# A change to a kernel

A Trainium2 kernel in raw Bass. Each change is traced through the code before it is run; then its result is given, and at the end why.

## The inputs

From the reference program:

~~~python
D_MODEL = 1024
BATCH = 1
SEQ = 256
DEPTH = 1
DEC_BATCH = 8
DEC_SEQ = 4
PAST_LEN = 2048
PAGE_SIZE = 128
N_META = 16
EPS = 1e-6
NEG_INF = -1e30
A_HEADS = 8
A_KV_HEADS = 2
A_HEAD_DIM = 64
A_GROUP = A_HEADS // A_KV_HEADS
WINDOW = 128
ATTN_BLOCK = 128
ROPE_THETA = 500000.0
ROPE_DIM = A_HEAD_DIM // 4
META_PAD = ATTN_BLOCK - N_META
B_HEADS = 4
B_KEY_DIM = 64
B_VAL_DIM = 128
GATE_RANK = 16
GATE_NORMALIZER = 16.0
GLA_CHUNK = 64
PEER_HEADS = 8
PEER_KEYS = 128
PEER_EXPERTS = PEER_KEYS * PEER_KEYS
PEER_QDIM = 128
PEER_HALF = PEER_QDIM // 2
PEER_TOPK = 16
PEER_BLOCK = 256
A_Q_WIDTH = A_HEADS * A_HEAD_DIM
A_KV_WIDTH = A_KV_HEADS * A_HEAD_DIM
B_QK_WIDTH = B_HEADS * B_KEY_DIM
B_V_WIDTH = B_HEADS * B_VAL_DIM
PROJ_SIZES = (A_Q_WIDTH, A_KV_WIDTH, A_KV_WIDTH, B_QK_WIDTH, B_QK_WIDTH, B_V_WIDTH, B_V_WIDTH, GATE_RANK, D_MODEL, D_MODEL)
PROJ_COLS = sum(PROJ_SIZES)
kernel_name = 'hybrid_swa_gla_peer_step'
_drawn_inputs = setup_inputs
def setup_inputs(seed: int = 0) -> dict:
    key = jax.random.key(seed)
    ks = jax.random.split(key, 21)
    def nrm(k, shape, scale):
        return jax.random.normal(k, shape, jnp.float32) * scale
    return {
        'x_prompt': nrm(ks[0], (BATCH, SEQ, D_MODEL), 1.0),
        'x_sample': nrm(ks[1], (DEC_BATCH, DEC_SEQ, D_MODEL), 1.0),
        'cache_k_window': nrm(ks[2], (DEPTH, DEC_BATCH, WINDOW, A_KV_HEADS, A_HEAD_DIM), 1.0),
        'cache_v_window': nrm(ks[3], (DEPTH, DEC_BATCH, WINDOW, A_KV_HEADS, A_HEAD_DIM), 1.0),
        'state_gla': nrm(ks[4], (DEPTH, DEC_BATCH, B_HEADS, B_KEY_DIM, B_VAL_DIM), 0.5),
        'meta_tokens': nrm(ks[5], (N_META, D_MODEL), 1.0),
        'g_norm_mix': 1.0 + nrm(ks[6], (DEPTH, D_MODEL), 0.05),
        'w_in': nrm(ks[7], (DEPTH, D_MODEL, PROJ_COLS), D_MODEL ** -0.5),
        'w_gate_up': nrm(ks[8], (DEPTH, GATE_RANK, B_QK_WIDTH), GATE_RANK ** -0.5),
        'b_gate': nrm(ks[9], (DEPTH, B_QK_WIDTH), 0.1),
        'attn_sinks': nrm(ks[10], (DEPTH, A_HEADS), 0.5),
        'g_gla_norm': 1.0 + nrm(ks[11], (DEPTH, B_VAL_DIM), 0.05),
        'w_branch_a': nrm(ks[12], (DEPTH, A_Q_WIDTH, D_MODEL), A_Q_WIDTH ** -0.5),
        'w_branch_b': nrm(ks[13], (DEPTH, B_V_WIDTH, D_MODEL), B_V_WIDTH ** -0.5),
        'w_out': nrm(ks[14], (DEPTH, D_MODEL, D_MODEL), D_MODEL ** -0.5),
        'g_norm_ffn': 1.0 + nrm(ks[15], (DEPTH, D_MODEL), 0.05),
        'w_peer_q': nrm(ks[16], (DEPTH, D_MODEL, PEER_HEADS * PEER_QDIM), D_MODEL ** -0.5),
        'peer_sub_keys': nrm(ks[17], (DEPTH, PEER_HEADS, 2, PEER_KEYS, PEER_HALF), PEER_HALF ** -0.5),
        'peer_u': nrm(ks[18], (DEPTH, PEER_EXPERTS, D_MODEL), D_MODEL ** -0.5),
        'peer_v': nrm(ks[19], (DEPTH, PEER_EXPERTS, D_MODEL), PEER_HEADS ** -0.5),
        'g_norm_final': 1.0 + nrm(ks[20], (D_MODEL,), 0.05),
    }
def setup_inputs(seed=0):
    import zlib
    import numpy as np
    out = dict(_drawn_inputs(seed))
    spreads = {}
    factors = {'attn_sinks': 8.0}
    for name, (base, spread) in spreads.items():
        noise = np.random.default_rng([zlib.crc32(name.encode()), seed]).standard_normal(out[name].shape)
        drawn = base * np.exp(spread * noise) if base else spread * noise
        out[name] = __import__('jax').numpy.asarray(drawn.astype(out[name].dtype))
    for name, factor in factors.items():
        out[name] = (out[name] * factor).astype(out[name].dtype)
    return out
~~~

## The kernel

This version passes the check below. Parts that the changes do not touch are left out, as marked.

~~~python
from contextlib import ExitStack
import numpy as np
import concourse.bass as bass
from concourse import mybir
F32 = mybir.dt.float32
F32R = mybir.dt.float32r
I32 = mybir.dt.int32
U32 = mybir.dt.uint32
ALU = mybir.AluOpType
ACT = mybir.ActivationFunctionType
AX_X = mybir.AxisListType.X
P = 128
D = 1024
KT = D // P
SEQ, META, DEC_B, DEC_T = 256, 16, 8, 4
SAMP = DEC_B * DEC_T
PAST, META_PAD, WINDOW = 2048, 112, 128
AH, AKV, AD = 8, 2, 64
# ... lines 19 to 21 left out
BH, BK, BV = 4, 64, 128
# ... lines 23 to 26 left out
EPS = 1e-6
# ... lines 28 to 30 left out
A, B, C = 0, 1, 2
COL = (0, 128, 256)
ROWS = (128, 128, SAMP + META)
# ... lines 34 to 36 left out
AB = 256
TILES = (A, B, C)
ORDER = (C, A, B)
Q0, K0, QB0, KB0, VB0, GB0, LR0, GA0, GR0 = 0, 512, 768, 1024, 1280, 1792, 2304, 2320, 3344
CST = dict(ident=128, cos=3 * ROPE, sin=3 * ROPE // 2, mask_a=176, mask_b=256, mask_s=320, gla=128, gla_s=SAMP,
           reset=NT, hsel=AH, batch=DEC_B * SAMP, batch_rows=DEC_B, iota=TOPK, rowsel=8, gcol=16, slots=4 * 32,
           quad=128)
# ... lines 44 to 91 left out
def psum_jobs():
    jobs = [("gvecT", "v")]
# ... lines 94 to 106 left out
             ("ga3", "a")]
    jobs += [(f"pTB.{i}", "a") for i in range(4)] + [("ga4", "a"), ("pvB", "a")]
# ... lines 109 to 118 stand in the diff
AT = {name: i for i, (name, _) in enumerate(JOBS)}
DRAINS = {k: [n for n, e in JOBS if e == k] for k in "vax"}
# ... lines 121 to 128 left out
GROUPS = 32
N_UNITS = 9
TILE_OF = (C, A, A, A, A, B, B, B, B)
NQ = N_UNITS * GROUPS
SUM_BANK = {C: 4, A: 6, B: 4}
# ... lines 134 to 142 left out
    return i // 2, i % 2
# ... lines 144 to 150 stand in the diff
    if n == 1:
# ... lines 152 to 170 stand in the diff
WORK_ORDINAL = {n: i + 1 for e in "va" for i, n in enumerate(WORK_DRAINS[e])}
def work_from(q):
    return [w[0] for w in WORK if w[2] == q]
def work_until(e, q):
    return [w[0] for w in WORK if w[1] == e and w[3] == q]
def hybrid_step(nc, x_prompt, x_sample, cache_k, cache_v, state_gla, meta_tokens, g_mix, w_in, w_gate_up, b_gate,
                sinks, g_gla, w_a, w_b, w_out, g_ffn, w_pq, sub_keys, peer_uv, g_final, cst_in,
                y_prompt, y_sample, nk_prompt, nv_prompt, ns_prompt, nk_sample, nv_sample, ns_sample):
    with ExitStack() as ctx:
# ... lines 180 to 188 left out
        def sem(name):
            return ctx.enter_context(nc.semaphore(name))
        ps = ctx.enter_context(nc.psum_tensor("ps", [P, 8, 512], F32))
        (cst, x, hT, gvec, gT, stat, xqc, gq, gfq, cstat, fst, keys), at = place(
            SB_BASE, ("cst", [P, CST_COLS]), ("x", [P, 2, D]), ("hT", [P, KT, NT]), ("gvec", [19, P]), ("gT", [P, 19]),
            ("stat", [P, 4, 4]), ("xqc", [P, 256]), ("gq", [P, 256]), ("gfq", [P, 256]),
            ("cstat", [P, 4]), ("fst", [P, 3, 4, 4]), ("keys", [P, PH, P]))
        (junk,), _ = place(at - 4096, ("junk", [P, 4, 256]))
# ... lines 197 to 211 left out
        (osq,), _ = place(h_at, ("osq", [P, 2 * BH, BV]))
        (ropet,), _ = place(h_at - 1280, ("ropet", [P, 10, 2 * ROPE]))
        (ats, kTs, sinkb, sinkr, sinkt, soft, softs, gate, yb, ybq, s0, st, vb, ke, vblk, eb, oss, _, lrT, wgu), end = place(
            at, ("ats", [SAMP, BH, SAMP]), ("kTs", [P, SAMP]), ("sinkb", [P, AH]), ("sinkr", [P, 1]),
            ("sinkt", [P, AH]), ("soft", [P, 6, AH]), ("softs", [P, 6, 2]), ("gate", [P, BH, NO]), ("yb", [P, 2, 512]),
            ("ybq", [P, BV]), ("s0", [P, 2, DEC_B, BV]), ("st", [P, 5, 2, BV]), ("vb", [P, 3, 512]),
            ("ke", [P, 3, 2, P]), ("vblk", [SAMP, DEC_B, BV]), ("eb", [P, 2, NT]), ("oss", [P, 3, 4, BH]),
            ("spent", [P, 2, NT]), ("lrT", [RANK, NT]), ("wgu", [RANK, 256]))
        marks = {}
        for name, shape in (("ats", 512), ("small", 128 + 32 * 3 + 192 + 64), ("gate", 4608), ("yb", 4608), ("s0", 8192),
                            ("st", 5120), ("vb", 6144), ("ke", 3072), ("vblk", 4096), ("eb", 2432), ("oss", 192),
                            ("mq", 2432), ("lrT", 1216), ("wgu", 1024)):
# ... lines 224 to 229 left out
        (sgq,), _ = place(marks["lrT"], ("sgq", [P, 2, 256]))
# ... lines 231 to 233 left out
        (sgb,), _ = place(marks["gate"], ("sgb", [P, KT, AB]))
# ... lines 235 to 257 left out
        (h2, hla), _ = place(t_at[1], ("h2", [P, 2, D]), ("hla", [P, 2, D], F32R))
        (gffn,), _ = place(yat_at, ("gffn", [P, D]))
        hl = (hla, hlb)
# ... lines 261 to 267 stand in the diff
        ident = C_("ident")
        x_in = [sem(f"x_in{t}") for t in TILES]
        ident_landed, cst_landed = sem("ident_landed"), sem("cst_landed")
        gains_landed = sem("gains_landed")
        small_landed = sem("small_landed")
        cache_landed = sem("cache_landed")
        unit_landed = [sem(f"unit_landed{s}") for s in range(7)]
        quarters_landed, keys_landed, e8_landed, gffn_landed = (sem(k) for k in ("quarters_landed", "keys_landed",
# ... lines 276 to 303 stand in the diff
        fv_ready, w_exp, routed = sem("fv_ready"), sem("w_exp"), sem("routed")
        listed, weights_listed = sem("listed"), sem("weights_listed")
        work_filled = sem("work_filled")
        work_drained = {"v": sem("work_drained_v"), "a": sem("work_drained_a")}
        spread, dotted, gelu_done, factored, wz_ready, combined = (sem(k) for k in (
# ... lines 309 to 315 stand in the diff
            return ps[:, AT[job] % 8, :]
        def release(ins, job):
            ins.then_inc(drained[DRAINER[job]], 1)
        def need(eng, *names):
            for name in names:
                eng.wait_ge(drained[DRAINER[name]], ORDINAL[name])
        def work_bank(job):
            return ps[:, WORK[WORK_AT[job]][4], :]
        def work_take(eng, job):
            eng.wait_ge(work_filled, WORK_AT[job] + 1)
            return work_bank(job)
        def work_release(ins, job):
            ins.then_inc(work_drained[WORK[WORK_AT[job]][1]], 1)
        def work_need(eng, job):
            eng.wait_ge(work_drained[WORK[WORK_AT[job]][1]], WORK_ORDINAL[job])
# ... lines 331 to 358 left out
        def _(sp):
# ... lines 360 to 367 left out
            for unit, i, last in UNITS:
# ... lines 369 to 378 left out
                if unit == "ga0":
                    sp.wait_ge(roped, 3)
                    need(sp, "kv0", "kv1", "kv2")
                    for c0, prompt, sample in ((512, nk_prompt, nk_sample), (640, nv_prompt, nv_sample)):
                        sp.dma_start(prompt[0, 0].rearrange("s g d -> s (g d)"),
                                     qkv[:, B, c0:c0 + P]).then_inc(mixer_out, 16)
                        sp.dma_start(sample[0, :, WINDOW - DEC_T:WINDOW].rearrange("b t g d -> b t (g d)"),
                                     qkv[0:SAMP, C, c0:c0 + P]).then_inc(mixer_out, 16)
                if unit == "gb":
                    for c in range(4):
                        cols, lanes = slice(256 * c, 256 * c + 256), slice(32 * c, 32 * c + 32)
# ... lines 390 to 397 left out
                if unit == "wq1":
                    sp.wait_ge(states_ready, 4 * 5)
# ... lines 400 to 403 left out
                    for p in range(2):
                        sp.dma_start(ns_sample[0, :, 2 * p:2 * p + 2].rearrange("b h d e -> (h d) b e"),
                                     s0[:, p]).then_inc(mixer_out, 16)
# ... lines 407 to 423 stand in the diff
        def _(pool):
# ... lines 425 to 427 left out
            for dst, src in ((wgu[:, :], w_gate_up[0]),
                             (sinkb[:, :], sinks[0:1, :].broadcast_to([P, AH]))):
                pool.dma_start(dst, src).then_inc(small_landed, 16)
            for dst, src in ((kc[:, :, :], cache_k[0].rearrange("b s g d -> s b (g d)")),
# ... lines 432 to 434 left out
                pool.dma_start(dst, src).then_inc(cache_landed, 16)
# ... lines 436 to 492 left out
        def _(pe):
# ... lines 494 to 578 left out
            def second_gate(mt):
                unit_ready(pe, f"gr{mt // 4}")
                cols_of(f"gr{mt // 4}", f"gr{mt}", (mt % 4) * P, P, AB)
# ... lines 582 to 704 left out
            for h in range(BH):
                lanes = slice(SAMP * h, SAMP * h + SAMP)
                pe.matmul(bank[lanes, 0:BV], ats[:, h, :], vb[0:SAMP, C, h * BV:h * BV + BV], start=True, stop=False)
            for b in range(DEC_B):
                for h in range(BH):
                    lanes = slice(SAMP * h, SAMP * h + SAMP)
# ... lines 711 to 726 left out
            def read_states(t):
# ... lines 728 to 730 left out
                for h in range(BH):
                    cols = slice(h * BV, h * BV + BV)
# ... lines 733 to 757 left out
            pe.wait_ge(c_ssq, 1)
# ... lines 759 to 763 left out
            pe.wait_ge(c_normed, 1)
# ... lines 765 to 776 left out
            for i in range(2):
                bank = open_(f"kk{i}").rearrange("p (h n) -> p h n", h=4)
# ... lines 779 to 784 stand in the diff
            for b in range(2):
                for c in range(4):
# ... lines 787 to 793 stand in the diff
                for k in range(4):
                    ins = pe.matmul(bank[:, 16 * k:16 * k + 16], lists[:, k].rearrange("p i k -> p (i k)"), C_("gcol"),
# ... lines 796 to 821 left out
            def spread_rows(k):
                q = SPREADS[k]
                t, g = TILE_OF[q // GROUPS], pick_of(q)[0]
                rows, v = (hlc[:, :], g % 4) if t == C else (hl[t][:, g // 8, :], g % 8)
# ... lines 826 to 829 left out
                for n in range(2):
                    cols = slice(512 * n, 512 * n + 512)
# ... lines 832 to 836 left out
            def combine(q):
# ... lines 838 to 840 left out
                part = 0 if t == C else g // 4
# ... lines 842 to 863 left out
            def turn_rows(out, t, half):
                pe.wait_ge(rows_normed, 4 + t)
# ... lines 866 to 870 left out
            def work(job):
                i, bank = WORK_AT[job], WORK[WORK_AT[job]][4]
                for earlier in WORK[i - 1::-1] if i else ():
                    if earlier[4] == bank:
                        work_need(pe, earlier[0])
                        break
                out, n = work_bank(job), int(job[-1])
                if job.startswith("za"):
                    ins = branch(out[:, 0:AB], "wa", n, yaT)
                elif job.startswith("zb"):
                    ins = branch(out[:, 0:AB], "wb", n, ybT)
                elif job[0:2] in ("wA", "wB"):
                    pe.wait_ge(merged, KT)
                    ins = out_quarter(out, "AB".index(job[1]), n)
                elif job[0:2] in ("hA", "hB"):
                    ins = turn_rows(out, "AB".index(job[1]), n)
                elif job.startswith("pq"):
                    ins = head_queries(out, n)
                elif job.startswith("ps"):
                    work_need(pe, f"pq{n}")
                    ins = head_scores(out, n)
# ... lines 892 to 910 stand in the diff
                assert DRAINS["a"][a_at[0]] == job, (job, DRAINS["a"][a_at[0]])
                a_at[0] += 1
                return take(act, job)
# ... lines 914 to 935 stand in the diff
            for j in range(AG):
                copy(qT[:, j, :], drains(f"qc{j}")[:, 0:NT], f"qc{j}")
# ... lines 938 to 941 left out
            for h in range(BH):
                copy(vbT[:, h, :], drains(f"vbT{h}")[:, 0:NT], f"vbT{h}")
            act.wait_ge(ld_abs, 1)
            act.activation(bcum[:, :, :], kt[:, :, :], ACT.Exp, scale=-1.0).then_inc(a_step, 1)
            act.wait_ge(a_step, 1)
            act.activation(bcum[:, :, :], bcum[:, :, :], ACT.Ln, bias=1.0).then_inc(ld_log, 1)
            act.wait_ge(b_ready, 1)
            act.activation(eb[:, :, :], bcum[:, :, :], ACT.Exp).then_inc(b_exp, 1)
            act.activation(kt[:, :, :], bcum[:, :, :], ACT.Exp, scale=-1.0).then_inc(b_exp, 1)
# ... lines 951 to 956 left out
            for h in range(BH):
                bank = take(act, f"gb{h}")
                act.activation(gate[:, h, :], bank[:, 0:NO], ACT.Sigmoid).then_inc(gate_sig, 1)
# ... lines 960 to 962 left out
            def probs(i, width):
                act.wait_ge(max_ready, i + 1)
                for h in range(AH):
                    act.activation(sm[:, h, 0:width], sm[:, h, 0:width], ACT.Exp, bias=soft[:, 1, h:h + 1],
                                   accum_out=soft[:, 3, h:h + 1])
# ... lines 968 to 992 left out
            for grp in range(2):
                act.activation(pss[:, grp, :], pss[:, grp, :], ACT.Exp, bias=softs[:, 1, grp:grp + 1],
                               accum_out=softs[:, 3, grp:grp + 1])
# ... lines 996 to 1002 left out
            for t in ORDER:
                job, r = f"keT{t}", ROWS[t]
                bank = drains(job).rearrange("p (c d) -> p c d", c=4)
# ... lines 1006 to 1015 stand in the diff
            for t in (A, B):
                bank = take(act, f"o{t}")
# ... lines 1018 to 1038 stand in the diff
                for c in range(4):
                    ins = act.activation(hlc[64 * half:64 * half + 32, 256 * c:256 * c + 256],
                                         part[32 * c:32 * c + 32, :].bitcast(F32), ACT.Copy)
            ins.then_inc(h2_split, 1)
            def list_exp(n):
                act.wait_ge(fv_ready, n + 1)
# ... lines 1045 to 1060 stand in the diff
                at = 16 * w + g
                act.wait_ge(dotted, q + 1)
                if q >= NS:
                    act.wait_ge(combined, q - NS + 1)
# ... lines 1065 to 1069 left out
                               ).then_inc(factored, 1)
                act.wait_ge(factored, q + 1)
# ... lines 1072 to 1078 stand in the diff
                    work_release(act.activation(out, bank.rearrange("p (k r) -> p k r", k=4), ACT.Copy), job)
                elif job.startswith("pq"):
                    if n > 1:
                        act.wait_ge(work_filled, WORK_AT[f"ps{n - 1}"] + 1)
# ... lines 1083 to 1088 left out
            def quarter_rows(t, part):
                if part == 0:
                    act.wait_ge(h2_split, 2 + t)
                for c in range(4):
                    ins = act.activation(xq[t][32 * c:32 * c + 32, part, :],
                                         x[32 * part:32 * part + 32, t, 256 * c:256 * c + 256], ACT.Copy)
# ... lines 1095 to 1110 stand in the diff
                    keep_work(job)
# ... lines 1112 to 1129 stand in the diff
            def link(ins):
                links[0] += 1
                ins.then_inc(v_step, 1)
                dve.wait_ge(v_step, links[0])
            def drains(job):
                assert DRAINS["v"][v_at[0]] == job, (job, DRAINS["v"][v_at[0]])
                v_at[0] += 1
# ... lines 1137 to 1162 stand in the diff
                r = ROWS[t]
# ... lines 1164 to 1175 left out
                dve.tensor_tensor(heads[:, :, half:ROPE], ropet[0:r, :, half:ROPE],
                                  ropet[0:r, :, ROPE + half:2 * ROPE], ALU.add).then_inc(roped, 1)
# ... lines 1178 to 1221 left out
            for p in range(2):
                job = f"qb{p}"
                bank = drains(job)
                for hh in range(2):
                    lanes = slice(hh * BK, hh * BK + BK)
# ... lines 1227 to 1252 left out
            for g in range(AKV):
                lanes = slice(g * AD, g * AD + AD)
# ... lines 1255 to 1295 left out
            for grp in range(2):
                job = f"soT{grp}"
                bank = drains(job)
                for g in range(AKV):
                    lanes = slice(g * AD, g * AD + AD)
# ... lines 1301 to 1317 left out
            for n in range(5):
# ... lines 1319 to 1322 left out
                for p in range(2):
                    for hh in range(2):
                        lanes = slice(hh * BK, hh * BK + BK)
# ... lines 1326 to 1335 left out
                release(ins, job)
                need(dve, job)
# ... lines 1338 to 1345 stand in the diff
            for p in range(2):
# ... lines 1347 to 1361 left out
            dve.tensor_tensor(mq[:, :], mq[:, :], sgq[:, 1, :], ALU.add).then_inc(c_merged, 1)
            dve.wait_ge(decayed, 1)
            def sample_state(m):
                lanes = slice((m % 2) * BK, (m % 2) * BK + BK)
                for i in range(2):
                    job = f"us{m}.{i}"
                    bank = drains(job).rearrange("p (b e) -> p b e", b=4)
                    part = s0[lanes, m // 2, 4 * i:4 * i + 4, :]
                    release(dve.tensor_tensor(part, part, bank[lanes], ALU.add), job)
# ... lines 1371 to 1379 stand in the diff
                release(dve.tensor_tensor(rows, bank.rearrange("r (h e) -> r h e", h=BH),
                                          oss[:, t, 3, :].unsqueeze(2).broadcast_to([P, BH, BV]), ALU.mult), job)
            def gate_read(t):
                job, cols = f"ybT{t}", slice(COL[t], COL[t] + P)
                bank = drains(job).rearrange("p (j r) -> p j r", j=BH)
                release(dve.tensor_tensor(ybT[:, :, cols], bank, gate[:, :, cols], ALU.mult), job)
# ... lines 1386 to 1395 left out
            release(dve.tensor_tensor(xqc[:, :], xqc[:, :], bank[:, 0:256], ALU.add), job)
# ... lines 1397 to 1414 stand in the diff
            bank = drains(job)[:, 0:256].rearrange("p (m c r) -> p c m r", m=2, c=4)
            release(dve.tensor_copy(htc[:, :, :].rearrange("p (c m) r -> p c m r", m=2), bank), job)
            dve.wait_ge(zeroed, 9)
            for i in range(2):
# ... lines 1419 to 1422 left out
                release(ins, job)
# ... lines 1424 to 1437 stand in the diff
                dve.scalar_tensor_tensor(out=h2[:, t, :], in0=x[:, t, :], scalar=stat[:, t, 3:4], in1=gffn[:, :],
                                         op0=ALU.mult, op1=ALU.mult).then_inc(rows_normed, 1)
# ... lines 1440 to 1529 left out
            release(ins, "list0")
# ... lines 1531 to 1537 stand in the diff
                    release(merge(drains(job), side, m), job)
                need(dve, job)
                merge_end(m)
            def dot(q):
# ... lines 1542 to 1545 left out
                rows = ps[:, half:half + 2, :]
                u = uv[slot_of(q)][:, 0:D].rearrange("p (a b) -> p a b", a=2)
                dve.tensor_tensor_reduce(u, rows, u, 1.0, 0.0, ALU.mult, ALU.add, dots[:, s:s + 1]).then_inc(dotted, 1)
            def drain_work(job, q):
# ... lines 1550 to 1555 left out
                elif job[0] == "w":
                    t = "AB".index(job[1])
                    part = x[:, t, 256 * n:256 * n + 256]
                    work_release(dve.tensor_tensor(part, part, bank[:, 0:256], ALU.add), job)
                    if n == 3:
                        work_need(dve, job)
                        dve.engine_nop().then_inc(x2_ready, 1)
                elif job[0] == "l":
# ... lines 1564 to 1571 stand in the diff
                    if 0 in steps:
                        work_need(dve, f"ps{n}")
# ... lines 1574 to 1602 stand in the diff
                ins.then_inc(y_ready, 1)
            def low_rows(t):
                dve.wait_ge(h2_high, 2 * t + 2)
                dve.tensor_tensor(hl[t][64:P, 0, :], h2[0:64, t, :], hl[t][0:64, 0, :].bitcast(F32), ALU.subtract)
                dve.tensor_tensor(hl[t][0:64, 1, :], h2[64:P, t, :], hl[t][64:P, 1, :].bitcast(F32), ALU.subtract
# ... lines 1608 to 1634 stand in the diff
_OUTS = [(1, SEQ, D), (DEC_B, DEC_T, D), (1, 1, WINDOW, AKV, AD), (1, 1, WINDOW, AKV, AD), (1, 1, BH, BK, BV),
# ... lines 1636 to 1648 left out
    for i, shape in enumerate(_OUTS):
# ... lines 1650 to 1653 left out
~~~

## The check

Each version is built for the chip and then run in the instruction-level simulator with its race detector on. The run must end, and the outputs must be finite and agree with the reference within bounds. A version can fail by a data race, a semaphore race, a deadlock, NaN or inf, wrong values, a read of memory that it has not written, or a refusal by the build. The simulator fills memory that was never written with NaN and refuses most reads of bytes that still belong to an earlier tile. The race detector takes semaphore waits and drains, with what follows from them, as order. Queue order serves between TensorE's matmuls and transposes, except in the row-tile case below; on another engine it does not order a compute instruction's write after an earlier compute instruction's read, whatever the distance. It also counts as data races, when nothing orders them, two engines on one PSUM bank and 32-partition quadrant, reads included; two matmuls from different row tiles of one tiling mode into one bank and quadrant; and two Pool instructions in which different Q7 cores both read or both write the same 16 partitions, the cores being counted from each operand's start partition. A wait on an engine's compute instruction covers its earlier compute instructions. Most reads of SBUF or PSUM bytes last written under another tensor's name are refused, padding included.

## Change 1, to the kernel above

~~~diff
--- before.py
+++ after.py
@@ -109,10 +109,10 @@
     jobs += [(f"keT{t}", "a") for t in ORDER] + [(f"AT{t}", "v") for t in ORDER] + [("ga5", "a")]
     jobs += [(f"up{n}", "v") for n in range(5)] + [("ga6", "a"), ("ga7", "a"), ("o2", "v"), ("cgr", "a"), ("ybT2", "v")]
     jobs += [("cza", "v"), ("czb", "v"), ("us0.0", "v"), ("us0.1", "v"), ("o0", "v"), ("mTq", "v"), ("us1.0", "v"),
-             ("us1.1", "v"), ("o1", "v"), ("woC", "v"), ("us2.0", "v"), ("us2.1", "v"), ("sqC", "v"), ("ybT0", "v"),
+             ("us1.1", "v"), ("o1", "v"), ("woC", "v"), ("us2.0", "v"), ("us2.1", "v"), ("sqC", "a"), ("ybT0", "v"),
              ("us3.0", "v"), ("us3.1", "v"), ("ybT1", "v"), ("hTC", "v"), ("gr0", "a"), ("pqC", "a"), ("pqTC", "a"),
-             ("kk0", "v"), ("kk1", "v"), ("psC", "a")]
-    jobs += [(f"gr{m}", "a") for m in range(1, 6)] + [("list0", "x"), ("gr6", "a"), ("gr7", "a"), ("za0", "v"),
+             ("kk0", "v"), ("kk1", "v"), ("gr1", "a"), ("psC", "a")]
+    jobs += [(f"gr{m}", "a") for m in range(2, 6)] + [("list0", "x"), ("gr6", "a"), ("gr7", "a"), ("za0", "v"),
                                                       ("zb0", "v")]
     return jobs
 JOBS = psum_jobs()
@@ -144,7 +144,10 @@
 SHARED = [8 if TILE_OF[q // GROUPS] == C else 2 for q in range(NQ)]
 SPREADS = [q for q in range(NQ) if q % GROUPS % SHARED[q] == 0]
 SPREAD_OF = [sum(p <= q for p in SPREADS) - 1 for q in range(NQ)]
-FIRST_ROUTE = {15: (0, 1), 16: (2, 3), 17: (4, 5), 18: (6, 7), 19: (8, 9), 20: (10,), 21: (11, 12), 22: (13,)}
+FIRST_ROUTE = {11: (0, 1), 12: (2, 3), 13: (4, 5), 14: (6,), 15: (7,), 16: (8,), 17: (9,), 18: (10,), 19: (11,),
+               20: (12,), 21: (13,)}
+FINALS = [(C, (0,)), (A, (0, 1, 2, 3)), (B, (0,)), (B, (1,)), (B, (2,)), (B, (3,))]
+FULL_AT = [GROUPS, 5 * GROUPS, NQ - 24, NQ - 16, NQ - 8, NQ]
 def route_at(n):
     return 38 + 16 * (n - 2)
 def steps_at(n, q):
@@ -152,19 +155,19 @@
         return FIRST_ROUTE.get(q, ())
     return (q - route_at(n),) if 0 <= q - route_at(n) < 14 else ()
 WORK = []
-for _m in range(1, KT):
-    WORK += [(f"za{_m}", "v", _m - 1, _m, 5 + (2 * _m) % 3), (f"zb{_m}", "v", _m - 1, _m, 5 + (2 * _m + 1) % 3)]
-WORK += [("wA0", "v", 7, 8, 6), ("wA1", "v", 7, 8, 7), ("wA2", "v", 8, 9, 5), ("wA3", "v", 8, 9, 6),
-         ("wB0", "v", 9, 10, 7), ("wB1", "v", 10, 11, 5), ("wB2", "v", 11, 12, 6), ("hA0", "a", 12, 12, 7),
-         ("hA1", "a", 12, 12, 5), ("pq1", "a", 13, 13, 6), ("ps1", "a", 14, 14, 7), ("wB3", "v", 15, 16, 5),
-         ("list1", "v", 23, 23, 6), ("hB0", "a", 30, 30, 5), ("hB1", "a", 31, 31, 5), ("pq2", "a", 33, 34, 5),
-         ("ps2", "a", 35, 36, 5), ("fq0", "v", 36, 37, 4)]
+for _i, _z in enumerate([f"za{_m}" for _m in range(1, KT)] + [f"zb{_m}" for _m in range(1, KT)]):
+    WORK += [(_z, "v", _i // 2 - 1, _i // 2, 5 + _i % 3)]
+WORK += [("wA0", "v", 6, 7, 7), ("wA1", "v", 6, 7, 5), ("wA2", "v", 7, 8, 6), ("wA3", "v", 7, 8, 7),
+         ("wB0", "v", 8, 9, 5), ("wB1", "v", 8, 10, 6), ("hA0", "a", 9, 9, 7), ("hA1", "a", 9, 9, 5),
+         ("pq1", "a", 10, 10, 7), ("ps1", "a", 10, 10, 5), ("wB2", "v", 10, 12, 6), ("wB3", "v", 12, 14, 7),
+         ("list1", "v", 22, 22, 6), ("hB0", "a", 30, 30, 5), ("hB1", "a", 31, 31, 5), ("pq2", "a", 33, 34, 5),
+         ("ps2", "a", 35, 36, 5), ("fq0", "a", 36, 37, 4)]
 for _n in range(2, N_UNITS):
     if _n > 2:
         WORK += [(f"pq{_n}", "a", route_at(_n) - 8, route_at(_n) - 7, 5), (f"ps{_n}", "a", route_at(_n) - 4,
                                                                         route_at(_n) - 3, 4)]
     WORK += [(f"list{_n}", "v", route_at(_n) + 14, route_at(_n) + 15, 5)]
-WORK += [("fq1", "v", 5 * GROUPS + 5, 5 * GROUPS + 5, 6), ("fq2", "v", NQ, NQ, 0)]
+WORK += [(f"fq{_i}", "a", FULL_AT[_i] + 4, FULL_AT[_i] + 5, 6) for _i in range(1, 5)] + [("fq5", "a", NQ, NQ, 6)]
 WORK.sort(key=lambda w: w[2])
 WORK_AT = {w[0]: i for i, w in enumerate(WORK)}
 WORK_DRAINS = {e: [w[0] for w in WORK if w[1] == e] for e in "va"}
@@ -261,7 +264,7 @@
         uv = (uv0, uv1, uv2, uv3, uv4, uv5, uv6, uv7)
         xq = (h2[:, 0, :].rearrange("p (q e) -> p q e", q=4), h2[:, 1, :].rearrange("p (q e) -> p q e", q=4),
               xqc[:, :].rearrange("p (q e) -> p q e", q=1))
-        QUARTERS = (4, 4, 1)
+        eps = stat[:, 3, 0:1]
         def C_(name):
             at, w = CST_AT[name]
             return cst[:, at:at + w]
@@ -276,28 +279,27 @@
                                                                                 "e8_landed", "gffn_landed"))
         mixer_out = sem("mixer_out")
         cache_copied = sem("cache_copied")
-        y_out = [sem(f"y_out{i}") for i in range(3)]
+        y_out = [sem(f"y_out{i}") for i in range(len(FINALS))]
         uv_landed = [sem(f"uv_landed{s}") for s in range(NS)]
         filled = sem("bank_filled")
         drained = {"v": sem("bank_drained_v"), "a": sem("bank_drained_a"), "x": sem("list_drained")}
         v_step = sem("v_step")
         a_step = sem("a_step")
         zeroed = sem("zeroed")
-        ssq_done, mean_done, root_done, rows_normed = (sem(k) for k in ("ssq_done", "mean_done", "root_done",
+        eps_ready, ssq_done, root_done, rows_normed = (sem(k) for k in ("eps_ready", "ssq_done", "root_done",
                                                                         "rows_normed"))
         roped = sem("roped")
         ld_abs, ld_log, b_ready, b_exp, last_ready, ket_exp = (sem(k) for k in ("ld_abs", "ld_log", "b_ready",
                                                                                 "b_exp", "last_ready", "ket_exp"))
-        gate_sig, first_gate_ready, second_gate_ready = sem("gate_sig"), sem("first_gate_ready"), sem("second_gate_ready")
+        gate_sig, first_gate_ready = sem("gate_sig"), sem("first_gate_ready")
         max_ready, probs_ready, scaled = sem("max_ready"), sem("probs_ready"), sem("scaled")
         qs_ready, smax_ready, sprobs_ready = sem("qs_ready"), sem("smax_ready"), sem("sprobs_ready")
         states_ready = sem("states_ready")
-        o_squared, o_mean, o_root = sem("o_squared"), sem("o_mean"), sem("o_root")
+        o_squared, o_root = sem("o_squared"), sem("o_root")
         qsz_ready, vblk_ready, sstate_ready = sem("qsz_ready"), sem("vblk_ready"), sem("sstate_ready")
         merged, c_merged, decayed = sem("merged"), sem("c_merged"), sem("decayed")
         x2_ready = sem("x2_ready")
-        c_ssq, c_mean, c_root, c_normed, c_high, c_low = (sem(k) for k in ("c_ssq", "c_mean", "c_root", "c_normed",
-                                                                           "c_high", "c_low"))
+        c_ssq, c_normed, c_high, c_low = (sem(k) for k in ("c_ssq", "c_normed", "c_high", "c_low"))
         h2_high, h2_split = sem("h2_high"), sem("h2_split")
         e8_ready = sem("e8_ready")
         kbd_ready = sem("kbd_ready")
@@ -309,7 +311,7 @@
             "spread", "dotted", "gelu_done", "factored", "wz_ready", "combined"))
         xq_ready, acc_read = sem("xq_ready"), sem("acc_read")
         pool_turn = sem("pool_turn")
-        fin_ssq, fin_mean, fin_root, y_ready = (sem(k) for k in ("fin_ssq", "fin_mean", "fin_root", "y_ready"))
+        fin_ssq, y_ready = sem("fin_ssq"), sem("y_ready")
         N_SMALL_IN, N_CACHE_IN, N_MIX_OUT = 2, 4, 8
         def take(eng, job):
             eng.wait_ge(filled, AT[job] + 1)
@@ -407,17 +409,16 @@
                     sp.wait_ge(filled, AT["kk1"] + 1)
                     sp.dma_start(e8raw, cst_in[:, CST_COLS:CST_COLS + E8_COLS]).then_inc(e8_landed, 16)
             sp.dma_start(gffn[:, :], g_ffn[0:1, :].broadcast_to([P, D])).then_inc(gffn_landed, 16)
-            for i, t in enumerate(ORDER):
+            for i, (t, parts) in enumerate(FINALS):
                 sp.wait_ge(y_ready, i + 1)
+                n, p0 = len(parts), parts[0]
+                rows = y_sample.rearrange("b t d -> (b t) d") if t == C else y_prompt[0, 128 * t + 32 * p0:128 * t + 32 * (p0 + n)]
                 for c in range(4):
                     cols, lanes = slice(256 * c, 256 * c + 256), slice(32 * c, 32 * c + 32)
-                    if t == C:
-                        dst = y_sample.rearrange("b t d -> (b t) d")[:, cols].rearrange("(q r) e -> r q e", q=1)
-                    else:
-                        dst = y_prompt[0, 128 * t:128 * t + 128, cols].rearrange("(q r) e -> r q e", q=4)
-                    sp.dma_start(dst, xq[t][lanes]).then_inc(y_out[i], 16)
+                    sp.dma_start(rows[:, cols].rearrange("(q r) e -> r q e", q=n), xq[t][lanes, p0:p0 + n]
+                                 ).then_inc(y_out[i], 16)
             sp.wait_ge(mixer_out, 16 * N_MIX_OUT)
-            for i in range(3):
+            for i in range(len(FINALS)):
                 sp.wait_ge(y_out[i], 16 * 4)
             sp.wait_ge(cache_copied, 16 * 2)
         @block.gpsimd
@@ -779,6 +780,7 @@
                 for h in range(4):
                     ins = pe.transpose(bank[:, h, :], keys[:, 4 * i + h, :], ident)
                 close(ins)
+            second_gate(1)
             bank = open_("psC")
             need(pe, "pqTC")
             pe.wait_ge(kbd_ready, 1)
@@ -787,7 +789,7 @@
                     ins = pe.matmul(bank[32 * c:32 * c + 32, 256 * b:256 * b + 256], qpc[:, b, 32 * c:32 * c + 32],
                                     kbd[:, 2 * c + b, :], start=True, stop=True)
             close(ins)
-            for mt in range(1, 6):
+            for mt in range(2, 6):
                 second_gate(mt)
             def spread_lists(bank, n):
                 pe.wait_ge(routed, n + 1)
@@ -892,19 +894,21 @@
                 elif job.startswith("list"):
                     ins = spread_lists(out, n)
                 else:
-                    t = ORDER[n]
-                    pe.wait_ge(acc_read, n + 1)
+                    t, parts = FINALS[n]
                     pe.wait_ge(fin_ssq, n + 1)
-                    ins = pe.matmul(out[:, 0:QUARTERS[t]], C_("quad"), fst[:, t, 0, 0:QUARTERS[t]], start=True, stop=True)
+                    ins = pe.matmul(out[:, 0:len(parts)], C_("quad"), fst[:, t, 0, parts[0]:parts[0] + len(parts)],
+                                    start=True, stop=True)
                 ins.then_inc(work_filled, 1)
             spread_rows(0)
+            for job in work_from(-1):
+                work(job)
             for q in range(NQ):
                 if q + 2 in SPREADS:
                     spread_rows(SPREADS.index(q + 2))
                 combine(q)
                 for job in work_from(q):
                     work(job)
-            work("fq2")
+            work("fq5")
         @block.scalar
         def _(act):
             def drains(job):
@@ -914,22 +918,25 @@
             a_at, spare = [0], mT[:, 0:4, 0:256]
             def copy(out, in_, job):
                 release(act.activation(out, in_, ACT.Copy), job)
+            def rms(out, mean_square):
+                return act.activation(out, mean_square, ACT.Sqrt, bias=eps[0:out.shape[0], :])
+            def load_sqrt():
+                act.activation(stat[:, 3, 1:2], eps, ACT.Sqrt)
             def squares(t):
                 act.wait_ge(x_in[t], 32 if t == C else 16)
                 r = ROWS[t]
                 if t:
                     act.wait_ge(ssq_done, t)
                 act.activation(spare[0:r], xrow[t][0:r, :].rearrange("p (a b) -> p a b", a=4), ACT.Square,
-                               accum_out=stat[0:r, t, 0:1]).then_inc(ssq_done, 1)
-            def root(t):
-                act.wait_ge(mean_done, t + 1)
-                act.activation(stat[0:ROWS[t], t, 2:3], stat[0:ROWS[t], t, 1:2], ACT.Sqrt).then_inc(root_done, 1)
-            squares(A)
-            root(A)
-            squares(B)
-            root(B)
-            squares(C)
-            root(C)
+                               scale=D ** -0.5, accum_out=stat[0:r, t, 0:1]).then_inc(ssq_done, 1)
+            def root(t, n):
+                act.wait_ge(ssq_done, n)
+                rms(stat[0:ROWS[t], t, 2:3], stat[0:ROWS[t], t, 0:1]).then_inc(root_done, 1)
+            act.wait_ge(eps_ready, 1)
+            load_sqrt()
+            for t in TILES:
+                squares(t)
+                root(t, t + 1)
             for t in TILES:
                 r = ROWS[t]
                 copy(qkv[0:r, t, 512:768], drains(f"kv{t}")[0:r, 0:256], f"kv{t}")
@@ -1006,10 +1013,12 @@
                 copy(ke[0:r, t], bank[0:r, 0:2, :], job)
             for mt in range(5, KT):
                 keep_gate(mt)
+            load_sqrt()
             bank = take(act, "o2")
-            act.activation(osq[:, 0, :], bank[:, 0:BV], ACT.Square, accum_out=oss[:, C, 0, 0:1]).then_inc(o_squared, 1)
-            act.wait_ge(o_mean, 1)
-            act.activation(oss[:, C, 2, 0:1], oss[:, C, 1, 0:1], ACT.Sqrt).then_inc(o_root, 1)
+            act.activation(osq[:, 0, :], bank[:, 0:BV], ACT.Square, scale=BV ** -0.5,
+                           accum_out=oss[:, C, 0, 0:1]).then_inc(o_squared, 1)
+            act.wait_ge(o_squared, 1)
+            rms(oss[:, C, 2, 0:1], oss[:, C, 0, 0:1]).then_inc(o_root, 1)
             quarter_gate(1, "cgr")
             need(act, "ga7")
             act.activation(mT[:, :, :], mT[:, :, :], ACT.Sigmoid).then_inc(first_gate_ready, 1)
@@ -1018,21 +1027,23 @@
                 act.wait_ge(o_squared, t + 1)
                 for h in range(BH):
                     ins = act.activation(osq[:, BH * t + h, :], bank[:, h * BV:h * BV + BV], ACT.Square,
-                                         accum_out=oss[:, t, 0, h:h + 1])
+                                         scale=BV ** -0.5, accum_out=oss[:, t, 0, h:h + 1])
                 ins.then_inc(o_squared, 1)
-                act.wait_ge(o_mean, t + 2)
-                act.activation(oss[:, t, 2, :], oss[:, t, 1, :], ACT.Sqrt).then_inc(o_root, 1)
+                act.wait_ge(o_squared, t + 2)
+                rms(oss[:, t, 2, :], oss[:, t, 0, :]).then_inc(o_root, 1)
             act.wait_ge(x2_ready, 1)
-            act.activation(sgq[:, 0, :], xqc[:, :], ACT.Square, accum_out=cstat[:, 0:1]).then_inc(c_ssq, 1)
-            act.wait_ge(c_mean, 1)
-            act.activation(cstat[:, 2:3], cstat[:, 1:2], ACT.Sqrt).then_inc(c_root, 1)
+            act.activation(sgq[:, 0, :], xqc[:, :], ACT.Square, scale=D ** -0.5, accum_out=cstat[:, 0:1]
+                           ).then_inc(c_ssq, 1)
+            release(rms(cstat[:, 2:3], drains("sqC")[:, 0:1]), "sqC")
             def keep_second(mt):
-                copy(sgb[:, mt, :], drains(f"gr{mt}")[:, 0:AB], f"gr{mt}")
+                job = f"gr{mt}"
+                release(act.activation(sgb[:, mt, :], drains(job)[:, 0:AB], ACT.Sigmoid), job)
             need(act, "ybT1")
             keep_second(0)
             need(act, "us3.1")
             copy(pqc[:, :], drains("pqC")[:, 0:256], "pqC")
             copy(qpc[:, :, :].rearrange("p b r -> p (b r)"), drains("pqTC")[:, 0:256], "pqTC")
+            keep_second(1)
             copy(sc[:, 0].rearrange("r h n -> r (h n)"), drains("psC"), "psC")
             act.wait_ge(c_low, 1)
             for half, part in enumerate((hiq, loq)):
@@ -1045,16 +1056,14 @@
                 act.activation(rt[:, 2:4], rt[:, 2:4], ACT.Exp).then_inc(w_exp, 1)
             def row_squares(i, t):
                 act.wait_ge(x2_ready, i + 1)
-                act.activation(h2[:, t, :], x[:, t, :], ACT.Square, accum_out=stat[:, t, 0:1]).then_inc(ssq_done, 1)
-                act.wait_ge(mean_done, 3 + i)
-                act.activation(stat[:, t, 2:3], stat[:, t, 1:2], ACT.Sqrt).then_inc(root_done, 1)
-            for mt in range(1, 6):
+                act.activation(h2[:, t, :], x[:, t, :], ACT.Square, scale=D ** -0.5, accum_out=stat[:, t, 0:1]
+                               ).then_inc(ssq_done, 1)
+                root(t, 3 + i)
+            keep_second(2)
+            keep_second(3)
+            list_exp(0)
+            for mt in range(4, KT):
                 keep_second(mt)
-            list_exp(0)
-            keep_second(6)
-            keep_second(7)
-            need(act, "gr7")
-            act.activation(sgb[:, :, :], sgb[:, :, :], ACT.Sigmoid).then_inc(second_gate_ready, 1)
             def weigh(q):
                 u, s = q // GROUPS, q % NS
                 g, w = pick_of(q)
@@ -1072,7 +1081,11 @@
                 act.activation(wz[s], C_("slots")[:, 32 * (g % 4):32 * (g % 4) + 32], ACT.Copy,
                                scale=acts[:, 1, s:s + 1]).then_inc(wz_ready, 1)
             def keep_work(job):
-                bank, n = work_take(act, job), int(job[-1])
+                n = int(job[-1])
+                if job.startswith("fq"):
+                    final_root(n)
+                    return
+                bank = work_take(act, job)
                 if job[0] == "h":
                     t = "AB".index(job[1])
                     out = hT[:, 4 * n:4 * n + 4, COL[t]:COL[t] + P]
@@ -1095,16 +1108,19 @@
                 if part == 3:
                     ins.then_inc(xq_ready, 1)
             def final_squares(i):
-                t = ORDER[i]
+                t, parts = FINALS[i]
                 act.wait_ge(acc_read, i + 1)
-                for part in range(QUARTERS[t]):
-                    ins = act.activation(junk[:, part, :], xq[t][:, part, :], ACT.Square,
+                for part in parts:
+                    ins = act.activation(junk[:, part, :], xq[t][:, part, :], ACT.Square, scale=D ** -0.5,
                                          accum_out=fst[:, t, 0, part:part + 1])
                 ins.then_inc(fin_ssq, 1)
             def final_root(i):
-                t = ORDER[i]
-                act.wait_ge(fin_mean, i + 1)
-                act.activation(fst[:, t, 2, 0:QUARTERS[t]], fst[:, t, 1, 0:QUARTERS[t]], ACT.Sqrt).then_inc(fin_root, 1)
+                t, parts = FINALS[i]
+                job, n, p0 = f"fq{i}", len(parts), parts[0]
+                if i == len(FINALS) - 1:
+                    load_sqrt()
+                bank = work_take(act, job)
+                work_release(rms(fst[:, t, 2, p0:p0 + n], bank[:, 0:n]), job)
             for q in range(NQ):
                 weigh(q)
                 for job in work_until("a", q):
@@ -1112,18 +1128,16 @@
                 for n in range(1, N_UNITS):
                     if 10 in steps_at(n, q):
                         list_exp(n)
-                if q == 9:
+                if q == 8:
                     row_squares(1, A)
                 if q == 28:
                     row_squares(2, B)
-                if q in (35, 163):
-                    final_squares(q // 128)
-                if q in (38, 166):
-                    final_root(q // 128)
+                if q - 3 in FULL_AT:
+                    final_squares(FULL_AT.index(q - 3))
                 if 64 <= q < 72:
                     quarter_rows(q // 68, q % 4)
-            final_squares(2)
-            final_root(2)
+            final_squares(5)
+            final_root(5)
         @block.vector
         def _(dve):
             links, v_at = [0], [0]
@@ -1137,26 +1151,30 @@
                 return take(dve, job)
             def drains_list():
                 return take(dve, "list0")
-            def mean(t, r, ssq, done):
-                ins = dve.tensor_scalar(stat[0:r, t, 1:2], stat[0:r, t, 0:1], 1.0 / D, EPS, ALU.mult, ALU.add)
-                ins.then_inc(done, 1)
+            dve.memset(eps, EPS).then_inc(eps_ready, 1)
             bank = drains("gvecT")
             release(dve.tensor_copy(gT[:, :], bank[:, 0:19]), "gvecT")
             need(dve, "gvecT")
-            for t in TILES:
+            def norm(t):
                 r = ROWS[t]
-                dve.wait_ge(ssq_done, t + 1)
-                mean(t, r, ssq_done, mean_done)
                 dve.wait_ge(root_done, t + 1)
                 link(dve.reciprocal(stat[0:r, t, 3:4], stat[0:r, t, 2:3]))
                 dve.tensor_scalar(hrow[0:r, t, :], xrow[t][0:r, :], stat[0:r, t, 3:4], None, ALU.mult
                                   ).then_inc(rows_normed, 1)
+            def keep_normed(t):
+                r = ROWS[t]
                 for half in range(2):
                     job = f"hT{t}.{half}"
                     bank = drains(job).rearrange("p (k r) -> p k r", k=4)
                     gain = gT[:, 4 * half:4 * half + 4].unsqueeze(2).broadcast_to([P, 4, r])
                     release(dve.tensor_tensor(hT[:, 4 * half:4 * half + 4, COL[t]:COL[t] + r], bank[:, :, 0:r], gain,
                                               ALU.mult), job)
+            norm(A)
+            norm(B)
+            keep_normed(A)
+            norm(C)
+            keep_normed(B)
+            keep_normed(C)
             dve.wait_ge(cst_landed, 16)
             dve.wait_ge(small_landed, 16 * N_SMALL_IN)
             def rope(t):
@@ -1338,8 +1356,6 @@
                 dve.engine_nop().then_inc(states_ready, 1)
             job = "o2"
             bank = drains(job)
-            dve.wait_ge(o_squared, 1)
-            dve.tensor_scalar(oss[:, C, 1, 0:1], oss[:, C, 0, 0:1], 1.0 / BV, EPS, ALU.mult, ALU.add).then_inc(o_mean, 1)
             dve.wait_ge(o_root, 1)
             link(dve.reciprocal(oss[:, C, 3, 0:1], oss[:, C, 2, 0:1]))
             release(dve.tensor_scalar(ybq[:, :], bank[:, 0:BV], oss[:, C, 3, 0:1], None, ALU.mult), job)
@@ -1371,9 +1387,6 @@
             def keep_read(t):
                 job = f"o{t}"
                 bank = drains(job)
-                dve.wait_ge(o_squared, t + 2)
-                dve.tensor_scalar(oss[:, t, 1, :], oss[:, t, 0, :], 1.0 / BV, EPS, ALU.mult, ALU.add
-                                  ).then_inc(o_mean, 1)
                 dve.wait_ge(o_root, t + 2)
                 link(dve.reciprocal(oss[:, t, 3, :], oss[:, t, 2, :]))
                 rows = yb[:, t, :].rearrange("r (h e) -> r h e", h=BH)
@@ -1397,18 +1410,11 @@
             need(dve, job)
             dve.engine_nop().then_inc(x2_ready, 1)
             sample_state(2)
-            job = "sqC"
-            bank = drains(job)
-            dve.wait_ge(c_ssq, 1)
-            ins = dve.tensor_scalar(cstat[:, 1:2], bank[:, 0:1], 1.0 / D, EPS, ALU.mult, ALU.add)
-            release(ins, job)
-            need(dve, job)
-            dve.engine_nop().then_inc(c_mean, 1)
-            gate_read(A)
-            dve.wait_ge(c_root, 1)
+            need(dve, "sqC")
             link(dve.reciprocal(cstat[:, 3:4], cstat[:, 2:3]))
             dve.scalar_tensor_tensor(out=h2q[:, :], in0=xqc[:, :], scalar=cstat[:, 3:4], in1=gq[:, :], op0=ALU.mult,
                                      op1=ALU.mult).then_inc(c_normed, 1)
+            gate_read(A)
             sample_state(3)
             gate_read(B)
             job = "hTC"
@@ -1424,14 +1430,13 @@
             need(dve, "kk1")
             dve.engine_nop().then_inc(kbd_ready, 1)
             def merge(bank, side, m):
+                if side == "b":
+                    need(dve, f"gr{m}")
                 if side == "a":
                     return dve.tensor_tensor(mT[:, m, :], bank[:, 0:AB], mT[:, m, :], ALU.mult)
                 return dve.tensor_tensor(sgb[:, m, :], bank[:, 0:AB], sgb[:, m, :], ALU.mult)
             def merge_end(m):
                 dve.tensor_tensor(mT[:, m, :], mT[:, m, :], sgb[:, m, :], ALU.add).then_inc(merged, 1)
-            def row_mean(i, t):
-                dve.wait_ge(ssq_done, 3 + i)
-                mean(t, P, ssq_done, mean_done)
             def norm_rows(i, t):
                 dve.wait_ge(root_done, 3 + i)
                 link(dve.reciprocal(stat[:, t, 3:4], stat[:, t, 2:3]))
@@ -1531,7 +1536,6 @@
             need(dve, "list0")
             dve.engine_nop().then_inc(weights_listed, 1)
             dve.wait_ge(first_gate_ready, 1)
-            dve.wait_ge(second_gate_ready, 1)
             for m in range(1):
                 for side in "ab":
                     job = f"z{side}{m}"
@@ -1564,8 +1568,6 @@
                     work_release(take_list(n, bank), job)
                     work_need(dve, job)
                     dve.engine_nop().then_inc(weights_listed, 1)
-                elif n < 2:
-                    final_mean(n, bank)
             def routing(q):
                 for n in range(1, N_UNITS):
                     steps = steps_at(n, q)
@@ -1574,29 +1576,22 @@
                     for step in steps:
                         route_step(n, step)
             def add_sums(i):
-                t = ORDER[i]
-                dve.wait_ge(combined, (GROUPS, 5 * GROUPS, NQ)[i])
-                if i:
+                t, parts = FINALS[i]
+                dve.wait_ge(combined, FULL_AT[i])
+                if i in (1, 2):
                     dve.wait_ge(xq_ready, i)
-                n = QUARTERS[t]
-                if t == C:
-                    out, sums = xqc[:, :], ps[:, SUM_BANK[t], 0:256]
+                n, p0 = len(parts), parts[0]
+                if n == 1:
+                    out, sums = xq[t][:, p0, :], ps[:, SUM_BANK[t] + p0 // 2, p0 % 2 * 256:p0 % 2 * 256 + 256]
                 else:
                     out, sums = h2[:, t, :].rearrange("p (a b) -> p a b", a=2), ps[:, SUM_BANK[t]:SUM_BANK[t] + 2, :]
                 dve.tensor_tensor(out, out, sums, ALU.add).then_inc(acc_read, 1)
-            def final_mean(i, bank):
-                t = ORDER[i]
-                ins = dve.tensor_scalar(fst[:, t, 1, 0:QUARTERS[t]], bank[:, 0:QUARTERS[t]], 1.0 / D, EPS, ALU.mult,
-                                        ALU.add)
-                work_release(ins, f"fq{i}")
+            def final_rows(i):
+                t, parts = FINALS[i]
+                n, p0 = len(parts), parts[0]
                 work_need(dve, f"fq{i}")
-                dve.engine_nop().then_inc(fin_mean, 1)
-            def final_rows(i):
-                t = ORDER[i]
-                n = QUARTERS[t]
-                dve.wait_ge(fin_root, i + 1)
-                link(dve.reciprocal(fst[:, t, 3, 0:n], fst[:, t, 2, 0:n]))
-                for part in range(n):
+                link(dve.reciprocal(fst[:, t, 3, p0:p0 + n], fst[:, t, 2, p0:p0 + n]))
+                for part in parts:
                     ins = dve.scalar_tensor_tensor(out=xq[t][:, part, :], in0=xq[t][:, part, :],
                                                    scalar=fst[:, t, 3, part:part + 1], in1=gfq[:, :], op0=ALU.mult,
                                                    op1=ALU.mult)
@@ -1608,27 +1603,22 @@
                                   ).then_inc(h2_split, 1)
             for q in range(NQ):
                 dot(q)
-                if q == 11:
+                if q == 9:
                     dve.wait_ge(gffn_landed, 16)
                     norm_rows(1, A)
                 if q == 29:
                     norm_rows(2, B)
                 for job in work_until("v", q):
                     drain_work(job, q)
-                if q == 10:
-                    row_mean(1, A)
-                if q == 28:
-                    row_mean(2, B)
                 if q in (24, 53):
                     low_rows(int(q > 24))
                 routing(q)
-                if q in (34, 162):
-                    add_sums(q // 128)
-                if q in (40, 168):
-                    final_rows(q // 128)
-            add_sums(2)
-            final_mean(2, work_take(dve, "fq2"))
-            final_rows(2)
+                if q - 2 in FULL_AT:
+                    add_sums(FULL_AT.index(q - 2))
+                if q - 6 in FULL_AT:
+                    final_rows(FULL_AT.index(q - 6))
+            add_sums(5)
+            final_rows(5)
 _INS = ["x_prompt", "x_sample", "cache_k_window", "cache_v_window", "state_gla", "meta_tokens", "g_norm_mix", "w_in",
         "w_gate_up", "b_gate", "attn_sinks", "g_gla_norm", "w_branch_a", "w_branch_b", "w_out", "g_norm_ffn",
         "w_peer_q", "peer_sub_keys", "peer_uv", "g_norm_final"]
~~~

### Trace

1. Hunks in order.
- Jobs: `sqC` goes to drainer "a"; `gr1` is placed before `psC`.
- Tables: `FIRST_ROUTE` now covers q=11..21. New `FINALS` and `FULL_AT` = 32, 160, 264, 272, 280, 288. `WORK` is re-timed, with `za*` first from q=-1 and `fq0..fq5` drained by ACT.
- `eps = stat[:, 3, 0:1]` replaces `QUARTERS`. The semaphores for the mean steps go; `eps_ready` comes.
- SP writes six output pieces.
- PE: `second_gate(1)` moves early, `fq` uses `FINALS`, and `work_from(-1)` runs after `spread_rows(0)`.
- ACT: scale inside Square, `rms` with bias `eps`, sigmoid per `gr`, `final_root` from the PSUM bank.
- DVE: `norm`/`keep_normed` reordered, mean steps removed, `need(dve, f"gr{m}")` in `merge`, `add_sums` by part, `final_rows` by part.

2. Is `eps` written before use? DVE starts with `dve.memset(eps, EPS).then_inc(eps_ready, 1)` and ACT waits `eps_ready` 1 before `load_sqrt()`. `stat` has four rows and the tiles use 0..2. Row 3 column 1 is the dummy output. The bias is a [r,1] SBUF operand, which ScalarE takes. Math: Square with scale D^-0.5 sums to x²/D, then sqrt(that + EPS), the same value as before.

3. First norms. `root(t, t+1)` waits `ssq_done` 1, 2, 3; DVE `norm(t)` waits `root_done` t+1. ACT's three roots depend on nothing from DVE but the memset. Later `root(t, 3 + i)` waits 4 and 5 against increments 4 and 5. The counts agree.

4. The ACT drain order must match `DRAINS["a"]`: cgr, sqC, gr0, pqC, pqTC, gr1, psC, gr2... ACT code does `quarter_gate(1, "cgr")`, then `drains("sqC")`, `keep_second(0)`, pqC, pqTC, `keep_second(1)`, psC, `keep_second(2)`. It matches. On PE, `second_gate(1)` stands after kk1 and before `open_("psC")`, matching the job list. DVE reads `cstat` column 2 after `need(dve, "sqC")`, whose increment sits on the rms itself.

5. Is `sgb` gated before its merge? `merge` side "b" has `need(dve, f"gr{m}")`, attached to the sigmoid's release. That closes it. `zb7` has index 13: PE at q=5, DVE at q=6. `wA0` at PE q=6 waits `merged` 8, which DVE supplies at q=6 after dot(6). No cycle.

6. Bank rotation. `wA0` bank 7 follows index 11 (bank 7); `wA1` bank 5 follows index 12; `wA2` bank 6 follows index 13; `hA0` bank 7 follows `wA3`; `hA1` bank 5 follows `wB0`, drained by DVE at q=9 after `norm_rows(1, A)`. That norm waits `root_done` 4 from ACT q=8, which waits `x2_ready` 2 from DVE q=8 (`wA3`). `pq1` and `ps1` at q=10 are both drained by ACT q=10. `wB2` bank 6 waits for `wB1`, drained at DVE q=10. The chain advances.

7. First route: steps 0 and 1 at q=11 need `ps1`, drained by ACT at q=10. Step 10 is at q=18, where ACT runs `list_exp(1)`; step 11 is at q=19. Step 13 is at q=21, and `list1` is issued at q=22. Consistent.

8. `work_from(-1)` issues `za1` in bank 5 and `za2` in bank 6 right after `spread_rows(0)`. `work` waits only for an earlier WORK job in the bank, and there is none. The last eight JOBS are gr3, gr4, gr5, list0, gr6, gr7, za0, zb0, so banks 5 and 6 each hold one of them. Formerly `combine(0)` stood in front, and it follows from dot(0), behind `zb0`. Which waits `spread_rows(0)` has is left out, so this stays an open suspicion.

9. Finals by part. C: `add_sums(0)` at q=34 waits combined 32; ACT squares at 35; PE `fq0` at 36 waits `fin_ssq` 1 and uses bank 4, already read out. A: `add_sums(1)` at 162, squares at 163, `fq1` at PE 164 in bank 6. At that time B sums into banks 4 and 5 and A's banks 6 and 7 are finished. Clean.

10. B, part 0: `FULL_AT[2]` = 288-24 = 264. The last B unit is q=256..287. `pick_of` returns `i // 2, i % 2` and `combine` has `part = 0 if t == C else g // 4`, so q=256..263 sum part 0, 264..271 part 1, 272..279 part 2, 280..287 part 3. The threshold `combined >= 264` is right for the values of part 0.

11. Which bank does that read touch? `ps[:, SUM_BANK[t] + p0 // 2, p0 % 2 * 256:...]`: for B part 0, bank 4 columns 0..255; part 1, bank 4 columns 256..511; parts 2 and 3, bank 5. All 128 partitions are read. Part 1 is what PE accumulates at q=264..271, in bank 4 too, different columns but the same bank and quadrants.

12. Does anything keep PE off bank 4 during the read? DVE at q=266 runs dot(266), then `add_sums(2)`, which waits only for combined 264. ACT's weigh(266) needs `dotted` 267, already given by dot(266), and then `combine(266)` may go. It needs nothing later on DVE. Nor does the read wait for combined 265 or 266. PE's `acc_read` wait in the `fq` branch was removed, and it concerned another bank anyway. The unseen lines of `combine` are unchanged from a version that read B's sums only after combined 288, so no such mid-unit wait was needed there.

13. The Trainium skill's PSUM page says collisions go by bank and 32-partition quadrant, not address, so disjoint columns still collide. Part 2 at q=282 repeats it in bank 5 against part 3. Part 1 at q=274 reads bank 4 while PE is in bank 5, which is safe.

14. The tail: ACT drains `fq2` at q=269, DVE `final_rows(2)` is at 270; `fq5` is issued after the loop and drained by `final_root(5)`. SP waits `y_out` 64 on each of six semaphores, four DMAs each. No deadlock.

15. Weighing: deadlock, values and space close on the printed lines. Step 8 is a possible earlier conflict of the same kind. Step 12 is a conflict that the printed lines leave unordered: a VectorE read of bank 4 beside TensorE writes to bank 4. The forecast is a data race by PSUM bank conflict.

Verdict before the run: it fails with a data race (chance of passing: 10 in 100).

### Result

The version failed with a data race.

~~~text
PsumBankConflict: PSUM bank conflict (core 0): DVE READ(ps) and the earlier PE WRITE(ps) both use PSUM bank 4, partitions 0-31, and nothing orders them: the earlier instruction is PE instruction #2371 and engine DVE is only synchronized with PE instructions through #2366.
Prior Instruction I-5141 :  PE Matmult wait:S[uv_landed1]>=592 out=[dt.float32@ps_set+2304:[[4096, 32], [1, 256]]] in=[dt.float32@uv1_148_set+1024:[[2048, 128], [1, 256]], dt.float32@wz_128_set+32:[[256, 128], [1, 32]]] start_tensor_calc=False stop_tensor_calc=True tile_size=(128, 32) tile_position=(0, 0) 
Current Instruction I-10030 : DVE TensorTensor wait:S[xq_ready]>=2 out=[dt.float32@h2_156_set+1024:[[2048, 128], [1, 256]]] in=[dt.float32@h2_156_set+1024:[[2048, 128], [1, 256]], dt.float32@ps_set+2048:[[4096, 128], [1, 256]]] op=AluOpType.add  update:S[acc_read]++1
~~~

## Trying a fix

Step 12 names it: `add_sums(2)` reads `ps_set+2048`, B's part 0 in bank 4, while the earlier PE write at `ps_set+2304` is part 1; DVE knows PE through #2366, not #2371. Step 13's part 2 repeats it, so each bank becomes one piece.

~~~diff
--- before.py
+++ after.py
@@ -147,6 +147,6 @@
 FIRST_ROUTE = {11: (0, 1), 12: (2, 3), 13: (4, 5), 14: (6,), 15: (7,), 16: (8,), 17: (9,), 18: (10,), 19: (11,),
                20: (12,), 21: (13,)}
-FINALS = [(C, (0,)), (A, (0, 1, 2, 3)), (B, (0,)), (B, (1,)), (B, (2,)), (B, (3,))]
-FULL_AT = [GROUPS, 5 * GROUPS, NQ - 24, NQ - 16, NQ - 8, NQ]
+FINALS = [(C, (0,)), (A, (0, 1, 2, 3)), (B, (0, 1)), (B, (2, 3))]
+FULL_AT = [GROUPS, 5 * GROUPS, NQ - 16, NQ]
 def route_at(n):
     return 38 + 16 * (n - 2)
@@ -168,5 +168,5 @@
                                                                         route_at(_n) - 3, 4)]
     WORK += [(f"list{_n}", "v", route_at(_n) + 14, route_at(_n) + 15, 5)]
-WORK += [(f"fq{_i}", "a", FULL_AT[_i] + 4, FULL_AT[_i] + 5, 6) for _i in range(1, 5)] + [("fq5", "a", NQ, NQ, 6)]
+WORK += [(f"fq{_i}", "a", FULL_AT[_i] + 4, FULL_AT[_i] + 5, 6) for _i in range(1, 3)] + [("fq3", "a", NQ, NQ, 6)]
 WORK.sort(key=lambda w: w[2])
 WORK_AT = {w[0]: i for i, w in enumerate(WORK)}
@@ -909,5 +909,5 @@
                 for job in work_from(q):
                     work(job)
-            work("fq5")
+            work("fq3")
         @block.scalar
         def _(act):
@@ -1137,6 +1137,6 @@
                 if 64 <= q < 72:
                     quarter_rows(q // 68, q % 4)
-            final_squares(5)
-            final_root(5)
+            final_squares(3)
+            final_root(3)
         @block.vector
         def _(dve):
@@ -1582,6 +1582,7 @@
                     dve.wait_ge(xq_ready, i)
                 n, p0 = len(parts), parts[0]
-                if n == 1:
-                    out, sums = xq[t][:, p0, :], ps[:, SUM_BANK[t] + p0 // 2, p0 % 2 * 256:p0 % 2 * 256 + 256]
+                if n < 4:
+                    out = xq[t][:, p0:p0 + n, :]
+                    sums = ps[:, SUM_BANK[t] + p0 // 2, 0:256 * n].rearrange("p (q e) -> p q e", q=n)
                 else:
                     out, sums = h2[:, t, :].rearrange("p (a b) -> p a b", a=2), ps[:, SUM_BANK[t]:SUM_BANK[t] + 2, :]
@@ -1618,6 +1619,6 @@
                 if q - 6 in FULL_AT:
                     final_rows(FULL_AT.index(q - 6))
-            add_sums(5)
-            final_rows(5)
+            add_sums(3)
+            final_rows(3)
 _INS = ["x_prompt", "x_sample", "cache_k_window", "cache_v_window", "state_gla", "meta_tokens", "g_norm_mix", "w_in",
         "w_gate_up", "b_gate", "attn_sinks", "g_gla_norm", "w_branch_a", "w_branch_b", "w_out", "g_norm_ffn",
~~~

`add_sums(2)` at q=274 now waits for `combined` 272, when parts 0 and 1 are whole and PE sums into bank 5; `add_sums(3)` waits for 288. `fq2` runs at 276, is drained at 277 and read at 278; four output semaphores each count 64. The new risks are the two-part access pattern and a later fault that the first one hid. Step 8's suspicion lies far before the failing instruction, so it weighs little. Chance of passing: 87 in 100.

The patched version passed the check.

The run confirms that the six edits together pass. They were not tested one by one, and the patched version was not run on a chip. The patch cures the fault: DVE reads a bank of B's sums only when both of its parts are complete. It gives up part of the change: B is finished in two pieces instead of four, and the first waits for `combined` 272 instead of 264. The check reported no other fault in the patched version.

## Why change 1 failed

The rule that decides the case goes by bank and 32-partition quadrant, not by bytes; the check text and the Trainium skill's PSUM page both state it. Before the change the last `add_sums` waited for `combined` to reach `NQ`, so no sums into B's banks were still to come.

A chip would likely be harmed where the accesses overlap (not run): the PSUM page says a TensorE write with a VectorE read there raises `PSUM_COLLISION` and mostly gives the reader wrong data.

The trace in hindsight. Steps 11 and 12 decided it. Step 12's clause that the removed `acc_read` wait "concerned another bank anyway" is true of `fq2`, the job beside this read, which uses bank 6. It does not hold for every `fq` job: `fq0` uses bank 4, which is `SUM_BANK[C]`; `fin_ssq`, raised after ACT's own `acc_read` wait, still covers it. Step 12 is also wrong that `add_sums(2)` waits only for `combined` 264: it waits for `xq_ready` 2 as well, as the message shows. ACT gives that increment at q = 71, so it orders nothing against the sums of part 1. Steps 10 and 12 rested in part on left-out lines of `pick_of` and `combine`; the reported pair and the pass agree with them. Step 8's open doubt about `work_from(-1)` did not come true in the check: the patched version leaves that code as it was and passed. Step 13's second conflict, part 2 read at q = 282 beside part 3 in bank 5, was never reported by a run; the patched version lacks it, reading bank 5 only after `combined` 288.

To carry over. When a read of PSUM sums is moved ahead of the end of accumulation, work out which bank and quadrants the matrix engine writes next: a finished column range is not free to read while a write to the same bank and quadrant is left unordered with the read.
